# A change to a kernel

A Trainium2 kernel in raw Bass. Each change is traced through the code before it is run; then its result is given, and at the end why.

## The inputs

From the reference program:

~~~python
D_MODEL = 1024
BATCH = 1
SEQ = 512
DEPTH = 1
NSA_HEADS = 8
NSA_KV_HEADS = 2
NSA_GROUP = NSA_HEADS // NSA_KV_HEADS
HEAD_DIM = 64
CMP_BLOCK = 32
CMP_STRIDE = 16
CMP_HIDDEN = 256
SEL_BLOCK = 64
SEL_TOPK = 8
WINDOW = 256
WIN_QBLOCK = 128
FORCE_SCORE = 1.0e4
RET_HEADS = 4
RET_QK_DIM = 64
RET_V_DIM = 128
RET_CHUNK = 128
D_FF = 4 * D_MODEL
ROPE_THETA = 10000.0
EPS = 1e-6
NEG_INF = -1.0e30
NSA_Q_DIM = NSA_HEADS * HEAD_DIM
NSA_KV_DIM = NSA_KV_HEADS * HEAD_DIM
NSA_GATE_DIM = 3 * NSA_HEADS
RET_QK_WIDTH = RET_HEADS * RET_QK_DIM
RET_V_WIDTH = RET_HEADS * RET_V_DIM
MIX_WIDTH = NSA_Q_DIM + RET_V_WIDTH
IN_SIZES = [NSA_Q_DIM, NSA_KV_DIM, NSA_KV_DIM, NSA_KV_DIM, NSA_KV_DIM, NSA_KV_DIM, NSA_KV_DIM,
            NSA_GATE_DIM, RET_QK_WIDTH, RET_QK_WIDTH, RET_V_WIDTH, RET_V_WIDTH]
IN_WIDTH = sum(IN_SIZES)
MLSTM_HEADS = 4
MLSTM_WIDTH = D_MODEL
MLSTM_VDIM = MLSTM_WIDTH // MLSTM_HEADS
MLSTM_QKDIM = MLSTM_VDIM // 2
MLSTM_CONV = 4
MLSTM_CHUNK = 64
def setup_inputs(seed=0):
    out = dict(first_inputs(seed))
    for name, value in second_inputs(seed + 1).items():
        if name != "x":
            out[name + "_2"] = value
    return out
def setup_inputs(seed=0):
    import zlib
    import numpy as np
    out = dict(_drawn_inputs(seed))
    spreads = {}
    factors = {'q_norm_w': 8.0,
     'k_norm_w': 8.0,
     'cmp_pe_k': 30.894,
     'cmp_pe_v': 7.093,
     'ret_norm_w': 3.652}
    for name, (base, spread) in spreads.items():
        noise = np.random.default_rng([zlib.crc32(name.encode()), seed]).standard_normal(out[name].shape)
        drawn = base * np.exp(spread * noise) if base else spread * noise
        out[name] = __import__('jax').numpy.asarray(drawn.astype(out[name].dtype))
    for name, factor in factors.items():
        out[name] = (out[name] * factor).astype(out[name].dtype)
    return out
~~~

## The kernel

This version passes the check below. Parts that the changes do not touch are left out, as marked.

~~~python
import math
from contextlib import ExitStack
import numpy as np
import concourse.bass as bass
from concourse import mybir
F32 = mybir.dt.float32
F32R = mybir.dt.float32r
ALU = mybir.AluOpType
ACT = mybir.ActivationFunctionType
AX = mybir.AxisListType.X
P = 128
S = 512
NT = S // P
D = 1024
DC = D // P
TILE_BLOCKS = 16
# ... lines 17 to 21 left out
ML_H, ML_DK, ML_DV = 4, 128, 256
S5_PAIRS, S5_G, S5_C = 16, 32, 16
IF_ROWS = 36
STEPS, RUN = 8, 64
# ... lines 26 to 35 left out
SPILLED = [f"{nm}{n}" for nm in ("xm", "om", "ga", "gb") for n in range(DC)]
# ... lines 37 to 68 left out
CHUNKS = plan_chunks()
INDEX = {name: g for g, (name, _) in enumerate(CHUNKS)}
FIRST_BLOCK = np.concatenate([[0], np.cumsum([k for _, k in CHUNKS])]).tolist()
NTILES = FIRST_BLOCK[-1] // TILE_BLOCKS
assert FIRST_BLOCK[-1] % TILE_BLOCKS == 0
def last_tile(g):
    return (FIRST_BLOCK[g + 1] - 1) // TILE_BLOCKS
# ... lines 76 to 122 left out
def build(nc, d, out):
    ctx = ExitStack()
    with ctx:
        sems = {}
        def sem(name):
            if name not in sems:
                sems[name] = ctx.enter_context(nc.semaphore(name))
            return sems[name]
# ... lines 131 to 136 left out
        def at(name, shape, off, dt=F32):
            return nc.alloc_sbuf_tensor_at(name, shape, dt, offset=off)
# ... lines 139 to 149 left out
        offB = region(32768)
# ... lines 151 to 158 left out
        mod = new("mod", [P, 48])
# ... lines 160 to 170 left out
        Fb = [new(f"F{i}", [P, S]) for i in range(2)]
# ... lines 172 to 229 left out
        offC = cur[0]
# ... lines 231 to 245 left out
        prod = at("prod", [P, S5_PAIRS, STEPS, S5_C], offY + 8192)
        U = at("U", [P, 4, STEPS, RUN], offX8)
        xs = [at("xs_re", [P, S5_PAIRS, RUN], offX8), at("xs_im", [P, S5_PAIRS, RUN], offX8 + 4096)]
        UG = at("UG", [P, S5_G, RUN], offC)
        YC = at("YC", [P, 4, STEPS, RUN], offB)
        GE = [at(f"GE{i}", [P, S], offB + 12288 + 2048 * i) for i in range(2)]
        zz = [at(f"zz{i}", [P, S5_PAIRS // 2, RUN], offC + 8192 + 2048 * i) for i in range(4)]
        YG = at("YG", [P, S5_G, RUN], offR)
        TOEP = at("TOEP", [P, STEPS, S], offB)
        TOEG = at("TOEG", [P, S5_G, P], offB + 16384)
        crib = [at("crb", [P, S5_PAIRS, 2 * S5_C], offB + 8192), at("cib", [P, S5_PAIRS, 2 * S5_C], offB + 10240)]
# ... lines 257 to 263 stand in the diff
        wif = at("wif", [P, DC, IF_ROWS], 227552)
        IF = at("IF", [P, S], offY)
        gr = [at("gr", [P, S], offY + 14336), Fb[1]]
# ... lines 267 to 280 left out
        gates = rest("gates", [P, 3, 2, S])
        GB = rest("GB", [P, 2, D])
# ... lines 283 to 285 left out
        G1b = rest("G1b", [P, D])
# ... lines 287 to 297 left out
        u_runs = nc.dram_tensor("u_runs", (S, S), F32, kind="Internal").ap()
        y_runs = nc.dram_tensor("y_runs", (S, S), F32, kind="Internal").ap()
        gain_rows = nc.dram_tensor("gain_rows", (2, D), F32, kind="Internal").ap()
        spill = nc.dram_tensor("spill", (len(SPILLED), P, S), F32, kind="Internal").ap()
# ... lines 302 to 314 left out
        def full(name):
            pool, b, k = product[name]
            return sem(f"full_{pool}{b}"), k
        def taken(name):
            pool, b, k = product[name]
            return sem(f"free_{pool}{b}"), k
        def bank_of(name):
            pool, b, _ = product[name]
            return pools[pool][b]
# ... lines 324 to 329 left out
            def due(self, name, k=1):
                self.waited[name] = self.waited.get(name, 0) + k
                return self.waited[name]
        @block.tensor
        def _(pe):
# ... lines 335 to 361 left out
            def gemm_pair(names):
                two = [bank("G") for _ in names]
                for k in range(DC):
                    pe.wait_ge(sem("A_ready"), T.due("A_ready"))
# ... lines 366 to 670 left out
                pe.wait_ge(sem("ug_in"), T.due("ug_in", 16 * STEPS))
# ... lines 672 to 803 left out
        def _(act):
            A = Count()
            split = [0]
            def hi_upto(t):
                while split[0] <= min(t, NTILES - 1):
                    n = split[0]
                    if n in gated_tiles:
                        act.wait_ge(sem("tile_gated"), gated_tiles.index(n) + 1)
                    else:
                        act.wait_ge(sem(f"raw_in{n % RAW}"), 16 * (n // RAW + 1))
                    if n >= 2:
                        pool, b, k = product[CHUNKS[last_chunk_of_tile(n - 2)][0]]
                        act.wait_ge(sem(f"full_{pool}{b}"), k)
                    act.activation(whi[n % 2][:], raw[n % RAW][:], ACT.Copy).then_inc(sem("hi_split"), 1)
                    split[0] += 1
            def take(name):
                t = last_tile(INDEX[name]) + 1
                if 2 <= t < NTILES and last_chunk_of_tile(t - 2) == INDEX[name]:
                    t -= 1
                hi_upto(t)
                act.wait_ge(*full(name))
                return bank_of(name)
# ... lines 826 to 913 left out
            for c, n in enumerate(WIN):
# ... lines 915 to 924 left out
                if c >= 4:
                    old = WIN[c - 4]
                    if old in ROPED:
                        act.wait_ge(sem("roped"), ROPED.index(old) + 1)
                    elif old in TURNED:
                        act.wait_ge(*full(f"turn_{old}"))
                if n in NORMED:
                    if NORMED.index(n):
                        act.wait_ge(*full(f"ssq_{NORMED[NORMED.index(n) - 1]}"))
# ... lines 934 to 1027 left out
            normed_out(2, last_tile(INDEX["dn3.1.1"]) + 1)
            def win_back(q):
                x, m = divmod(q, 4)
# ... lines 1031 to 1038 stand in the diff
                    act.wait_ge(*full("if"))
                    ps = bank_of("if")
                    act.activation(IF[0:IF_ROWS], ps[0:IF_ROWS], ACT.Identity, bias=p_("b_if", rows=IF_ROWS))
                    act.activation(gr[0][0:IF_ROWS], ps[64:64 + IF_ROWS], ACT.Copy).then_inc(taken("if")[0], 1)
                ps = take(f"us{c}")
                act.activation(U[:, c].rearrange("p j n -> p n j"), ps[:].rearrange("p (n j) -> p n j", j=STEPS),
# ... lines 1045 to 1047 left out
                if c == 2:
                    act.wait_ge(*full("kcols"))
# ... lines 1050 to 1073 stand in the diff
                        act.wait_ge(*full(f"ein{x}.{half}"))
                act.wait_ge(sem("toep_zero"), A.due("toep_zero"))
                act.wait_ge(sem("toep_in"), A.due("toep_in", 16 * STEPS))
                for q in range(4):
                    gs = slice(8 * q, 8 * q + 8)
                    act.activation(TOEG[:, gs, :].rearrange("p g (j c) -> p g j c", j=STEPS),
                                   TOEP[:, :, P * q:P * q + P].rearrange("p j (g c) -> p g j c", g=8),
                                   ACT.Copy).then_inc(sem("toep_ready"), 1)
            def runs_out():
# ... lines 1083 to 1097 stand in the diff
                    act.wait_ge(sem("ys_ready"), c - 1)
                act.activation(GE[c % 2][:].rearrange("p (n j) -> p n j", j=STEPS), YC[:, c].rearrange("p j n -> p n j"),
# ... lines 1100 to 1106 left out
            def head_in(h):
                for c in range(2):
                    act.wait_ge(*full(f"v{h}.{c}"))
                    ps = bank_of(f"v{h}.{c}")
# ... lines 1111 to 1114 left out
            def head_decay(h):
                act.wait_ge(sem("nb_ready"), A.due("nb_ready"))
                nb = bank_of(f"nb{h}")
                for j in range(NT):
# ... lines 1119 to 1124 left out
                    act.activation(E[h % 2][:, TRI[j]:TRI[j] + P], NBd[:, j, :], ACT.Exp,
                                          bias=AEC[:, 0, j, h:h + 1]).then_inc(sem("e_ready"), 1)
# ... lines 1127 to 1133 stand in the diff
                act.activation(sd[:], sd[:], ACT.Sqrt).then_inc(sem("sd_ready"), 1)
                act.wait_ge(sem("sd_ready"), A.did("sd_ready"))
            def head_rows(h):
# ... lines 1137 to 1139 left out
                for i in range(NT):
                    n = f"mn{h}.{i}"
                    act.activation(H[:, i, :], bank_of(n)[:, 0:ML_DV], ACT.Identity, scale=sd[:, i:i + 1],
                                   bias=nmr[:, i:i + 1]).then_inc(taken(n)[0], 1)
            def head_high(h):
                for c in range(2):
                    act.wait_ge(sem("hf_out"), A.due("hf_out"))
                    act.activation(Bhi[:, 2 * h + c], Fb[c][:], ACT.Copy).then_inc(sem("hf_hi"), 1)
# ... lines 1148 to 1150 left out
            def load_xm(h):
                for c in range(2):
                    q = SPILLED.index(f"xm{2 * h + c}")
                    spilled(q)
                    act.dma_start(XM[h % 2][:, c, 3:3 + S], spill[q]).then_inc(sem(f"xm_in{h % 2}"), 16)
            def load_so(h):
                if h >= 2:
                    act.wait_ge(sem("so_used"), h - 1)
                for c in range(2):
                    q = SPILLED.index(f"om{2 * h + c}")
                    spilled(q)
                    act.dma_start(SO[h % 2][:, c], spill[q]).then_inc(sem(f"so_in{h % 2}"), 16)
            for k, name in enumerate(SPILLED + [""]):
                if k - 4 in HEAD_AT:
                    h = HEAD_AT.index(k - 4)
                    head_root(h)
                    hi_upto(last_tile(INDEX[name]) + 1)
                    head_rows(h)
                if name:
                    ps = take(name)
# ... lines 1171 to 1173 left out
                    act.activation(stage[k % 3][:], ps[:], ACT.Sigmoid if kind == "om" else ACT.Identity,
                                   bias=p_(f"b_{kind}", n)).then_inc(taken(name)[0], 1)
# ... lines 1176 to 1183 stand in the diff
                    act.wait_ge(sem("act_step"), A.did("act_step"))
                    act.activation(gr[0][32:36], gr[0][32:36], ACT.Ln, bias=1.0).then_inc(sem("if_a"), 1)
# ... lines 1186 to 1196 left out
                if k == 10:
                    act.wait_ge(*full("aec"))
                    ps = bank_of("aec")
                    act.activation(AEC[:].rearrange("p a b c -> p (a b c)"), ps[:, 0:32], ACT.Copy).then_inc(taken("aec")[0], 1)
                if k == 10:
                    for q in range(4):
                        act.wait_ge(*full(f"yrun{q}"))
# ... lines 1204 to 1211 stand in the diff
                    gelus(0 if k == 15 else 2)
                    gelus(1 if k == 15 else 3)
                for h, b in enumerate(HEAD_AT):
                    if k == b + 6:
                        head_high(h)
                    if k == b:
# ... lines 1218 to 1223 stand in the diff
                            load_xm(h + 2)
                    if k == b + 2:
                        load_so(h)
                    if k == b + 4 and h < ML_H - 1:
                        silus(h + 1)
            hi_upto(last_tile(INDEX["gv0"]) + 1)
            head_high(ML_H - 1)
            for n in range(DC):
                for x, nm, fn, bias in [(1, "gv", ACT.Copy, None), (2, "gg", ACT.Sigmoid, None),
                                        (0, "md", ACT.Copy, None)]:
                    ps = take(f"{nm}{n}")
                    if x == 1 and n == 0:
                        act.wait_ge(sem("conv_done"), ML_H)
                        act.wait_ge(*full(f"v{ML_H - 1}.1"))
# ... lines 1238 to 1240 left out
                    act.activation(G8[x][:], ps[:], fn, **kw).then_inc(taken(f"{nm}{n}")[0], 1)
                    if x == 2:
                        act.wait_ge(sem(f"gates_in{n % 3}"), 32 * (n // 3 + 1))
                        act.activation(gates[:, n % 3], gates[:, n % 3], ACT.Sigmoid).then_inc(sem("gates_ready"), 1)
# ... lines 1245 to 1278 left out
        def _(pool):
            def low_parts(a, b):
                with pool.Fori(0, (b - a) // 2) as pair:
                    for slot in range(2):
                        pool.wait_ge(sem("hi_split"), pair * 2 + (a + slot + 1))
                        for q in range(4):
                            part = slice(512 * q, 512 * q + 512)
                            pool.tensor_tensor(wlo[slot][:, part], raw[slot][:, part], rd(whi[slot][:, part]),
                                               ALU.subtract).then_inc(sem("lo_split"), 1)
            def low_part(t):
                pool.wait_ge(sem("hi_split"), t + 1)
                for q in range(4):
                    part = slice(512 * q, 512 * q + 512)
                    pool.tensor_tensor(wlo[t % 2][:, part], raw[t % RAW][:, part], rd(whi[t % 2][:, part]),
                                       ALU.subtract).then_inc(sem("lo_split"), 1)
# ... lines 1294 to 1300 left out
            n_ahead = last_tile(INDEX["wout.0.0"]) + 1
            low_parts(0, n_ahead - n_ahead % 2)
            if n_ahead % 2:
                low_part(n_ahead - 1)
            for u in range(len(UNITS)):
# ... lines 1306 to 1312 stand in the diff
        def _(dve):
# ... lines 1314 to 1316 left out
                dve.bn_stats(st4[:, i, x, :], X[:, i, x * S:(x + 1) * S]).then_inc(sem("dve_step"), 1)
                dve.wait_ge(sem("dve_step"), v.did("dve_step"))
# ... lines 1319 to 1321 left out
                    ins.then_inc(sem("dve_step"), 1)
                    dve.wait_ge(sem("dve_step"), v.did("dve_step"))
# ... lines 1324 to 1330 left out
                    ins.then_inc(sem("dve_step"), 1)
                    dve.wait_ge(sem("dve_step"), v.did("dve_step"))
# ... lines 1333 to 1335 left out
            def all_parts(s):
                for k in range(DC):
                    n = f"xT{s}.{k}"
                    if s < 2:
# ... lines 1340 to 1343 left out
                        dve.sem_inc(sem("A_ready"), 1)
# ... lines 1345 to 1368 left out
                    ins.then_inc(sem("dve_step"), 1)
                    dve.wait_ge(sem("dve_step"), v.did("dve_step"))
# ... lines 1371 to 1379 left out
            def split_to(hi, lo, f, name):
                dve.tensor_copy(hi, f).then_inc(sem("dve_step"), 1)
                dve.wait_ge(sem("dve_step"), v.did("dve_step"))
                tt(lo, f, rd(hi), ALU.subtract).then_inc(sem(name), 1)
# ... lines 1384 to 1396 left out
            def rope_chunk(n, c):
# ... lines 1398 to 1405 left out
                tt(o, f[:], rope[:, 0], ALU.mult).then_inc(sem("dve_step"), 1)
                dve.wait_ge(sem("dve_step"), v.did("dve_step"))
                tt(Fb[0][:], ps[:], rope[:, 1], ALU.mult).then_inc(taken(f"rot_{n}")[0], 1)
                dve.wait_ge(*taken(f"rot_{n}"))
                tt(o, o, Fb[0][:], ALU.add).then_inc(sem("roped"), 1)
# ... lines 1411 to 1431 left out
            def cmp_scores(i):
# ... lines 1433 to 1440 left out
                dve.tensor_reduce(m8[0][:], c[:], AX, ALU.max).then_inc(sem("dve_step"), 1)
                dve.wait_ge(sem("dve_step"), v.did("dve_step"))
                tt(c[:], c[:], m8[0][:].unsqueeze(2).to_broadcast([P, HEADS, NCMP_PAD]), ALU.subtract).then_inc(sem("cs_ready"), 1)
# ... lines 1444 to 1448 left out
                dve.tensor_reduce(m8[1][:], c[:], AX, ALU.add).then_inc(sem("dve_step"), 1)
                dve.wait_ge(sem("dve_step"), v.did("dve_step"))
                dve.reciprocal(m8[2][:], m8[1][:]).then_inc(sem("dve_step"), 1)
                dve.wait_ge(sem("dve_step"), v.did("dve_step"))
                tt(m8[3][:], m8[2][:], GT[:, i, 0:8], ALU.mult)
                tt(c[:], c[:], m1, ALU.mult).then_inc(sem("dve_step"), 1)
                dve.wait_ge(sem("dve_step"), v.did("dve_step"))
# ... lines 1456 to 1481 left out
                dve.bn_stats(st4[:, NT - 1, 0, :], ps[:, (NT - 1) * P:]).then_inc(sem("dve_step"), 1)
                dve.wait_ge(sem("dve_step"), v.did("dve_step"))
                for i in range(NT - 1):
                    dve.bn_aggr(mv[:, i, :], st4[:, i, 0, :])
                dve.bn_aggr(mv[:, NT - 1, :], st4[:, NT - 1, 0, :]).then_inc(sem("dve_step"), 1)
                dve.wait_ge(sem("dve_step"), v.did("dve_step"))
# ... lines 1488 to 1490 left out
                dve.reciprocal(sd[:], sd[:]).then_inc(sem("dve_step"), 1)
                dve.wait_ge(sem("dve_step"), v.did("dve_step"))
# ... lines 1493 to 1523 left out
                    dve.reciprocal(RS[:], RS[:]).then_inc(sem("dve_step"), 1)
                    dve.wait_ge(sem("dve_step"), v.did("dve_step"))
# ... lines 1526 to 1578 left out
                dve.tensor_copy(Bhi[:, 0:4, cols], o4).then_inc(sem("dve_step"), 1)
                dve.wait_ge(sem("dve_step"), v.did("dve_step"))
# ... lines 1581 to 1615 left out
            def ada_tile():
# ... lines 1617 to 1621 left out
                dve.tensor_tensor_reduce(junk[:], adaw[t % 3][:], cB[:], 1.0, 0.0, ALU.mult, ALU.add,
                                                mod[:, t:t + 1]).then_inc(sem("ada_used"), 1)
# ... lines 1624 to 1629 left out
            def s5_angles():
                dve.wait_ge(sem("s5_a"), v.due("s5_a"))
                tt(c16(1), lre, c16(0), ALU.mult).then_inc(sem("dve_step"), 1)
                dve.wait_ge(sem("dve_step"), v.did("dve_step"))
                tt(c16(2), lim, c16(0), ALU.mult).then_inc(sem("s5_d"), 1)
                dve.wait_ge(sem("s5_d"), v.did("s5_d"))
                ts(c16(8), c16(2), 1.0 / (2 * math.pi), ROUND, ALU.mult, ALU.add).then_inc(sem("dve_step"), 1)
                dve.wait_ge(sem("dve_step"), v.did("dve_step"))
                ts(c16(8), c16(8), ROUND, None, ALU.subtract).then_inc(sem("dve_step"), 1)
                dve.wait_ge(sem("dve_step"), v.did("dve_step"))
# ... lines 1640 to 1643 left out
                    stt(c16(2), c16(8), -k, c16(2), ALU.mult, ALU.add).then_inc(sem("dve_step"), 1)
                    dve.wait_ge(sem("dve_step"), v.did("dve_step"))
                ts(c16(5), c16(2), math.pi - 1e-6, -math.pi + 1e-6, ALU.min, ALU.max).then_inc(sem("dve_step"), 1)
                dve.wait_ge(sem("dve_step"), v.did("dve_step"))
                stt(c16(6), c16(5), -1.0, c16(5), ALU.mult, ALU.max).then_inc(sem("dve_step"), 1)
                dve.wait_ge(sem("dve_step"), v.did("dve_step"))
                ts(c16(6), c16(6), -1.0, math.pi / 2, ALU.mult, ALU.add).then_inc(sem("s5_d"), 1)
                dve.wait_ge(sem("s5_d"), v.did("s5_d"))
            def s5_factors():
                dve.wait_ge(sem("s5_a"), v.due("s5_a", 3))
                tt(ar1, mag, co, ALU.mult).then_inc(sem("dve_step"), 1)
                dve.wait_ge(sem("dve_step"), v.did("dve_step"))
                ts(ar1, ar1, 1.0, None, ALU.subtract).then_inc(sem("dve_step"), 1)
                dve.wait_ge(sem("dve_step"), v.did("dve_step"))
                tt(ai, mag, si, ALU.mult).then_inc(sem("dve_step"), 1)
                dve.wait_ge(sem("dve_step"), v.did("dve_step"))
                tt(den, lre, lre, ALU.mult).then_inc(sem("dve_step"), 1)
                dve.wait_ge(sem("dve_step"), v.did("dve_step"))
                tt(t1, lim, lim, ALU.mult).then_inc(sem("dve_step"), 1)
                dve.wait_ge(sem("dve_step"), v.did("dve_step"))
                tt(den, den, t1, ALU.add).then_inc(sem("dve_step"), 1)
                dve.wait_ge(sem("dve_step"), v.did("dve_step"))
                dve.reciprocal(den, den).then_inc(sem("dve_step"), 1)
                dve.wait_ge(sem("dve_step"), v.did("dve_step"))
                for z, (a, b_, op) in ((zr, (ar1, ai, ALU.add)), (zi, (ai, ar1, ALU.subtract))):
                    tt(t1, a, lre, ALU.mult).then_inc(sem("dve_step"), 1)
                    dve.wait_ge(sem("dve_step"), v.did("dve_step"))
                    tt(t2, b_, lim, ALU.mult).then_inc(sem("dve_step"), 1)
                    dve.wait_ge(sem("dve_step"), v.did("dve_step"))
                    tt(z, t1, t2, op).then_inc(sem("dve_step"), 1)
                    dve.wait_ge(sem("dve_step"), v.did("dve_step"))
                    tt(z, z, den, ALU.mult).then_inc(sem("dve_step"), 1)
                    dve.wait_ge(sem("dve_step"), v.did("dve_step"))
                dve.tensor_copy(pw[:, 0, 0], co).then_inc(sem("dve_step"), 1)
                dve.wait_ge(sem("dve_step"), v.did("dve_step"))
                dve.tensor_copy(pw[:, 0, 1], si).then_inc(sem("dve_step"), 1)
                dve.wait_ge(sem("dve_step"), v.did("dve_step"))
            def s5_squares(m0, m1):
                for m in range(m0, m1):
                    tt(t1, pw[:, m, 0], pw[:, m, 0], ALU.mult).then_inc(sem("dve_step"), 1)
                    dve.wait_ge(sem("dve_step"), v.did("dve_step"))
                    tt(t2, pw[:, m, 1], pw[:, m, 1], ALU.mult).then_inc(sem("dve_step"), 1)
                    dve.wait_ge(sem("dve_step"), v.did("dve_step"))
                    tt(pw[:, m + 1, 0], t1, t2, ALU.subtract).then_inc(sem("dve_step"), 1)
# ... lines 1688 to 1694 left out
            def powers():
                def times(dst, src, q):
# ... lines 1697 to 1700 left out
                    u, w_ = (dbl[x][:, 0:n, 0:16] for x in range(2))
# ... lines 1702 to 1704 left out
                    tt(w_, a_i, q_r, ALU.mult).then_inc(sem("dve_step"), 1)
                    dve.wait_ge(*step())
                    tt(o_r, o_r, u, ALU.subtract)
                    tt(o_i, o_i, w_, ALU.add).then_inc(sem("dve_step"), 1)
# ... lines 1709 to 1717 left out
            def run_decay():
# ... lines 1719 to 1721 left out
                dve.tensor_copy(dec[:], t1.unsqueeze(2).to_broadcast([P, S5_PAIRS, RUN])).then_inc(sem("dve_step"), 1)
# ... lines 1723 to 1754 left out
            def s5_win(x, part):
# ... lines 1756 to 1763 left out
                else:
                    tt(win[x][:], win[x][:], prod[:], [ALU.subtract, ALU.add][x]).then_inc(sem("dve_step"), 1)
# ... lines 1766 to 1768 left out
            def s5_out(h):
                shape = [P, S5_PAIRS // 2, STEPS, S5_C]
                ks = slice(8 * h, 8 * h + 8)
                p_r, p_i = (apw[:, 1:STEPS + 1, y, ks].rearrange("p t k -> p k t").unsqueeze(3).to_broadcast(shape)
                            for y in range(2))
                c_r, c_n = (cri[y][:, ks].unsqueeze(2).to_broadcast(shape) for y in range(2))
# ... lines 1775 to 1786 stand in the diff
                if n == 1:
                    s5_angles()
                elif n == 2:
                    s5_factors()
                elif 3 <= n < 7:
                    s5_squares(2 * n - 6, 2 * n - 4)
                elif n == 7:
                    powers()
                elif n == 8:
                    run_decay()
                elif n == 9:
# ... lines 1798 to 1801 left out
            for g, kg in enumerate(FF1_GROUPS):
                for j in range(kg):
# ... lines 1804 to 1809 left out
                    tt(Blo[:, j], r[:], rd(Bhi[:, j]), ALU.subtract).then_inc(sem("B_ready"), 1)
# ... lines 1811 to 1835 left out
            tt(mod[:], mod[:], p_("bada", 0, 48), ALU.add).then_inc(sem("dve_step"), 1)
            dve.wait_ge(sem("dve_step"), v.did("dve_step"))
            for a in (8, 16, 32, 40):
                ts(mod[:, a:a + 8], mod[:, a:a + 8], 1.0, None, ALU.add).then_inc(sem("dve_step"), 1)
                dve.wait_ge(sem("dve_step"), v.did("dve_step"))
            dve.sem_inc(sem("mod_ready"), 1)
            rows_of("dn3", 2)
            dve.wait_ge(sem("s5_in"), v.due("s5_in", 80))
            ts(crib[1][:], crib[1][:], -1.0, None, ALU.mult).then_inc(sem("cri_ready"), 1)
# ... lines 1845 to 1852 stand in the diff
            ins.then_inc(sem("toep_zero"), 1)
            dve.wait_ge(sem("toep_zero"), v.did("toep_zero"))
# ... lines 1855 to 1860 stand in the diff
                ts(CA[:, 0], XM[h % 2][:, 0, 0:S], p_("cw", 4 * k), p_("cb", k), ALU.mult, ALU.add)
# ... lines 1862 to 1870 left out
                dve.sem_inc(sem("conv_done"), 1)
            def gate_rows(part):
# ... lines 1873 to 1883 left out
                elif part == 2:
                    dve.wait_ge(sem("if_a"), v.due("if_a"))
                    tt(gr[1][32:36, :], gr[1][32:36, :], gr[0][32:36, :], ALU.subtract).then_inc(sem("dve_step"), 1)
# ... lines 1887 to 1890 left out
                else:
                    dve.wait_ge(sem("if_a"), v.due("if_a"))
                    tt(gr[1][0:4, :], i_, gr[0][0:4, :], ALU.subtract).then_inc(sem("dve_step"), 1)
# ... lines 1894 to 1896 left out
                    stt(gr[0][0:4, :], gr[0][0:4, :], -1.0, i_, ALU.mult, ALU.subtract).then_inc(sem("if_d"), 1)
# ... lines 1898 to 1900 left out
            def run_states(half):
# ... lines 1902 to 1914 left out
                tt(z1, z1, s1, ALU.subtract).then_inc(sem("dve_step"), 1)
# ... lines 1916 to 1931 left out
            dve.wait_ge(sem("u_out"), v.due("u_out", 64))
# ... lines 1933 to 1949 left out
            def conv_out(h):
                for c in range(2):
                    dve.wait_ge(sem("cs2_ready"), v.due("cs2_ready"))
                    if h and c == 0:
                        dve.wait_ge(*full(f"mk{h - 1}"))
                    dve.tensor_copy(XCh[:, c], CA[:, c]).then_inc(sem("dve_step"), 1)
                    dve.wait_ge(sem("dve_step"), v.did("dve_step"))
                    tt(XCl[:, c], CA[:, c], rd(XCh[:, c]), ALU.subtract).then_inc(sem("xc_ready"), 1)
# ... lines 1958 to 1964 left out
            def weighted(h):
                for j in range(NT):
                    n = S - j * P
                    a = TRI[j]
                    dve.wait_ge(*full(f"ms{h}.{j}"))
                    ps = bank_of(f"ms{h}.{j}")
                    dve.wait_ge(sem("e_ready"), v.due("e_ready"))
                    tt(W[:, a:a + n], ps[:, 0:n], E[h % 2][:, a:a + n], ALU.mult).then_inc(taken(f"ms{h}.{j}")[0], 1)
                    dve.wait_ge(*taken(f"ms{h}.{j}"))
# ... lines 1974 to 2004 left out
            def head_out(h):
                dve.wait_ge(sem(f"so_in{h % 2}"), v.due(f"so_in{h % 2}", 32))
                for c in range(2):
# ... lines 2008 to 2010 left out
                    stt(Fb[c][:], ps[:], p_("mg", k), SO[h % 2][:, c], ALU.mult, ALU.mult).then_inc(taken(f"hT{h}.{c}")[0], 1)
# ... lines 2012 to 2014 left out
            def head_low(h):
                for c in range(2):
                    k = 2 * h + c
                    dve.wait_ge(sem("hf_hi"), v.due("hf_hi"))
                    tt(Blo[:, k], Fb[c][:], rd(Bhi[:, k]), ALU.subtract).then_inc(sem("B_ready"), 1)
# ... lines 2020 to 2039 left out
            for n in range(DC):
                dve.wait_ge(*taken(f"md{n}"))
                dve.wait_ge(sem("gates_ready"), v.due("gates_ready"))
                tt(Y[:, n], G8[0][:], gates[:, n % 3, 0], ALU.mult).then_inc(sem("dve_step"), 1)
# ... lines 2044 to 2046 left out
                tt(G8[1][:], G8[1][:], gates[:, n % 3, 1], ALU.mult).then_inc(sem("dve_step"), 1)
# ... lines 2048 to 2052 left out
                if n == 5:
                    dve.wait_ge(sem("gain_in"), v.due("gain_in", 16))
                if n >= 5:
                    gate_tile(n - 5, [0] if n < 7 else [1], G1b)
            def centred(i):
                x = X[:, i, :]
                stt(x, x, mv[:, i, 0:1], GB[:, 0], ALU.subtract, ALU.mult).then_inc(sem("dve_step"), 1)
# ... lines 2060 to 2064 left out
            def gained(i):
                x = X[:, i, :]
                stt(x, x, sd[:, i:i + 1], GB[:, 1], ALU.mult, ALU.add).then_inc(sem("x_final"), 1)
                dve.wait_ge(sem("x_final"), v.did("x_final"))
            def again(i):
                x = X[:, i, :]
                dve.scalar_tensor_tensor(x, x, sd[:, i:i + 1], GB[:, 1], ALU.mult, ALU.add,
                                         accum_out=tot[:, i:i + 1]).then_inc(sem("x_final"), 1)
                dve.wait_ge(sem("x_final"), v.did("x_final"))
# ... lines 2074 to 2085 left out
            dve.wait_ge(sem("gb_in"), v.due("gb_in", 32))
# ... lines 2087 to 2100 left out
            for g, kg in enumerate(FF2_GROUPS):
                for j in range(kg):
# ... lines 2103 to 2115 left out
                    if k == 7:
                        dve.wait_ge(sem("gain_in"), v.due("gain_in", 16))
# ... lines 2118 to 2123 left out
                if g == 2:
                    dve.wait_ge(sem("gb_in"), v.due("gb_in", 32))
# ... lines 2126 to 2134 left out
        def _(sp):
            L = Count()
            def tiles(a, b):
                pairs = (b - a) // 2
                if a >= RAW and pairs > 2:
                    with sp.Fori(0, pairs) as pair:
                        for x in range(2):
                            slot = (a + x) % RAW
                            sp.wait_ge(sem("lo_split"), pair * 8 + 4 * (a + x - RAW + 1))
                            sp.dma_start(raw[slot][:], d["ws"][bass.ds(pair * 2 + (a + x), 1)]
                                         .rearrange("o p n -> (o p) n")).then_inc(sem(f"raw_in{slot}"), 16)
                    a += 2 * pairs
                for t in range(a, b):
                    if t >= RAW:
                        sp.wait_ge(sem("lo_split"), 4 * (t - RAW + 1))
                    sp.dma_start(raw[t % RAW][:], d["ws"][t]).then_inc(sem(f"raw_in{t % RAW}"), 16)
# ... lines 2151 to 2161 left out
            for w, nm in enumerate(("w1k", "w1v")):
                sp.dma_start(w1[w][:], d[nm].rearrange("p (a b) -> p a b", a=16)).then_inc(sem("w1_in"), 16)
            sp.wait_ge(sem("norm_rows"), L.due("norm_rows", NT))
            sp.dma_start(rope[:], d["rope"].rearrange("p (a b) -> p a b", a=2)).then_inc(sem("rope_tab"), 16)
            n_win = last_tile(INDEX[WIN[-1]]) + 3
            for x, (t, nm) in enumerate(((w2k, "w2k"), (w2v, "w2v"))):
                sp.dma_start(t[:], d[nm].rearrange("p (a b) -> p a b", a=2)).then_inc(sem("w2_in"), 16)
# ... lines 2169 to 2179 left out
            sp.wait_ge(sem("mix_done"), L.due("mix_done"))
            sp.dma_start(cB[:], d["c"].partition_broadcast(P)).then_inc(sem("cB_in"), 16)
            for k in range(DC):
                sp.wait_ge(*full(f"xT1.{k}"))
            sp.dma_start(wif[:], d["wif"].rearrange("p (k n) -> p k n", k=DC)).then_inc(sem("wif_in"), 16)
# ... lines 2185 to 2194 left out
            n_ff1 = last_tile(INDEX["dn3.1.1"]) + 3
            tiles(n_out + 24, n_ff1)
            for k in range(DC):
# ... lines 2198 to 2201 left out
                sp.dma_start(crib[x][:], d[["creb", "cimb"][x]].rearrange("p (a b) -> p a b", a=16))\
                  .then_inc(sem("s5_in"), 16)
# ... lines 2204 to 2229 stand in the diff
                sp.dma_start(GB[:, x], d[nm].partition_broadcast(P)).then_inc(sem("gb_in"), 16)
            tiles(n_mix, n_mix + 2)
            for k in range(DC):
                sp.wait_ge(*full(f"xT3.{k}"))
            sp.dma_start(G2b[:], gain_rows[1].partition_broadcast(P)).then_inc(sem("gain_in"), 16)
            tiles(n_mix + 2, NTILES)
            ov = out.rearrange("(i p) n -> i p n", p=P)
            for i in range(NT):
                sp.wait_ge(sem("x_final"), NT + i + 1)
# ... lines 2239 to 2361 left out
~~~

## The check

Each version is built for the chip and then run in the instruction-level simulator with its race detector on. The run must end, and the outputs must be finite and agree with the reference within bounds. A version can fail by a data race, a semaphore race, a deadlock, NaN or inf, wrong values, a read of memory that it has not written, or a refusal by the build. The simulator fills memory that was never written with NaN and refuses most reads of bytes that still belong to an earlier tile.

## Change 1, to the kernel above

~~~diff
--- before.py
+++ after.py
@@ -257,7 +257,7 @@
         wint = [at("wint_re", [P, S5_PAIRS, P], offB + 16384), at("wint_im", [P, S5_PAIRS, P], offB + 24576)]
         cri = [at("cre", [P, S5_PAIRS, S5_C], offY + 2048), at("cim", [P, S5_PAIRS, S5_C], offY + 3072)]
         stage = [at(f"stage{i}", [P, S], offY + 4096 + 2048 * i) for i in range(3)]
-        prod2 = at("prod2", [P, S5_PAIRS // 2, STEPS, S5_C], offB)
+        prod2 = [at(f"prod2{i}", [P, S5_PAIRS // 2, STEPS, S5_C], (offB, offC + 8192)[i]) for i in range(2)]
         cur[0] = offR
         YShi, YSlo = rest("YShi", [P, 4, S], F32R), rest("YSlo", [P, 4, S], F32R)
         assert cur[0] == offU
@@ -1031,8 +1031,6 @@
                 act.wait_ge(*full(f"wt{q}"))
                 act.activation(wint[x][:, 4 * m:4 * m + 4, :], bank_of(f"wt{q}")[:].rearrange("p (k s) -> p k s", k=4),
                                ACT.Copy).then_inc(taken(f"wt{q}")[0], 1)
-            runs = u_runs.rearrange("(g c) (j n) -> j c g n", c=S5_C, j=STEPS)
-            y_of_step = y_runs.rearrange("(g c) (j n) -> j c g n", c=S5_C, j=STEPS)
             act.wait_ge(sem("up_used"), sum(FF1_GROUPS))
             for c in range(4):
                 if c == 2:
@@ -1050,24 +1048,7 @@
                     act.activation(stage[2][:], bank_of("kcols")[:], ACT.Copy).then_inc(taken("kcols")[0], 1)
                 act.wait_ge(*taken(f"us{c}"))
                 act.dma_start(u_runs[c * P:(c + 1) * P, :], U[:, c].rearrange("p j n -> p (j n)")).then_inc(sem("u_out"), 16)
-            def runs_in():
-                act.wait_ge(*full("kcols"))
-                for q in range(8):
-                    act.wait_ge(*full(f"wt{q}"))
-                act.wait_ge(sem("u_out"), A.due("u_out", 64))
-                for j in range(STEPS):
-                    lo = S5_C * (STEPS - 1 - j)
-                    act.dma_start(UG[lo:lo + S5_C, :, :], runs[j]).then_inc(sem("ug_in"), 16)
             hi_upto(last_tile(INDEX["us3"]) + 1)
-            runs_in()
-            for x, m in enumerate((16, 40)):
-                act.dma_start(gain_rows[x].rearrange("(k p) -> p k", p=P), mod[:, m:m + 8],
-                              allow_slow_non_contiguous=True).then_inc(sem("gain_out"), 16)
-            def toeplitz_in():
-                act.wait_ge(sem("krows_ready"), A.due("krows_ready"))
-                for j in range(STEPS):
-                    act.dma_start(TOEP[S5_C * (STEPS - 1 - j):P, j, :], Fb[0][0:S5_C * (j + 1), :])\
-                       .then_inc(sem("toep_in"), 16)
             def toeplitz_groups():
                 for half in range(2):
                     for x in range(2):
@@ -1083,15 +1064,6 @@
                 for q in range(4):
                     act.activation(YG[:].rearrange("p (k x) n -> p x k n", x=2)[:, q % 2, 8 * (q // 2):8 * (q // 2) + 8], bank_of(f"yrun{q}")[:].rearrange("p (g n) -> p g n", g=8),
                                    ACT.Copy).then_inc(taken(f"yrun{q}")[0], 1)
-                for q in range(4):
-                    act.wait_ge(*taken(f"yrun{q}"))
-                for j in range(STEPS):
-                    act.dma_start(y_of_step[j], YG[S5_C * j:S5_C * j + S5_C, :, :]).then_inc(sem("y_out"), 16)
-            def y_back():
-                act.wait_ge(sem("y_out"), A.due("y_out", 16 * STEPS))
-                for c in range(4):
-                    act.dma_start(YC[:, c].rearrange("p j n -> p (j n)"), y_runs[c * P:(c + 1) * P, :])\
-                       .then_inc(sem(f"yc_in{c}"), 16)
             def gelus(c):
                 act.wait_ge(sem(f"yc_in{c}"), 16)
                 if c >= 2:
@@ -1127,7 +1099,9 @@
                     act.wait_ge(sem("e_ready"), A.did("e_ready"))
             def head_qk(h):
                 for x, n in enumerate((f"mq{h}", f"mk{h}")):
-                    ps = take(n)
+                    hi_upto(last_tile(INDEX[n]))
+                    act.wait_ge(*full(n))
+                    ps = bank_of(n)
                     act.activation(QK[:, x], ps[:], ACT.Copy, scale=[ML_DK ** -0.5, 1.0][x]).then_inc(taken(n)[0], 1)
             def head_root(h):
                 act.wait_ge(sem("rvar_ready"), A.due("rvar_ready"))
@@ -1176,8 +1150,6 @@
                 if k:
                     act.wait_ge(*taken(SPILLED[k - 1]))
                     act.dma_start(spill[k - 1], stage[(k - 1) % 3][:]).then_inc(sem(f"spilled{(k - 1) % 3}"), 16)
-                if k == 0:
-                    toeplitz_in()
                 if k == 1:
                     act.wait_ge(sem("if_d"), A.due("if_d"))
                     act.activation(gr[0][32:36], gr[0][32:36], ACT.Exp, scale=-1.0).then_inc(sem("act_step"), 1)
@@ -1204,8 +1176,6 @@
                     load_xm(0)
                     load_xm(1)
                     runs_out()
-                if k == 13:
-                    y_back()
                 if k == 11:
                     silus(0)
                 if k in (15, 20):
@@ -1218,6 +1188,7 @@
                         head_in(h)
                     if k == b + 1:
                         head_qk(h)
+                        hi_upto(last_tile(INDEX[f"mk{h}"]) + 1)
                         head_decay(h)
                         if h < ML_H - 2:
                             act.wait_ge(sem("conv_done"), h + 1)
@@ -1306,7 +1277,25 @@
                 gated(u)
             if n_ahead % 2:
                 low_part(n_ahead)
-            low_parts(n_ahead + n_ahead % 2, NTILES - NTILES % 2)
+            t = last_tile(INDEX["dn3.1.1"]) + 2
+            low_parts(n_ahead + n_ahead % 2, t - t % 2)
+            if t % 2:
+                low_part(t - 1)
+            pool.wait_ge(sem("A_ready"), 3 * DC)
+            low_part(t)
+            a = t + 1 + (t + 1) % 2
+            if a > t + 1:
+                low_part(t + 1)
+            t = last_tile(INDEX["mix.1.1"]) + 1
+            low_parts(a, t - t % 2)
+            if t % 2:
+                low_part(t - 1)
+            pool.wait_ge(sem("x_final"), NT)
+            low_part(t)
+            a = t + 1 + (t + 1) % 2
+            if a > t + 1:
+                low_part(t + 1)
+            low_parts(a, NTILES - NTILES % 2)
             if NTILES % 2:
                 low_part(NTILES - 1)
         @block.vector
@@ -1775,12 +1764,12 @@
                 for x, (u, w_, op) in enumerate(((p_r, p_i, ALU.add), (p_i, p_r, ALU.subtract))):
                     o = cout[x][h][:]
                     tt(o, c_r, u, ALU.mult)
-                    tt(prod2[:], c_n, w_, ALU.mult).then_inc(sem("dve_step"), 1)
+                    tt(prod2[h][:], c_n, w_, ALU.mult).then_inc(sem("dve_step"), 1)
                     dve.wait_ge(*step())
                     if x == 0:
-                        ins = tt(o, o, prod2[:], ALU.add)
+                        ins = tt(o, o, prod2[h][:], ALU.add)
                     else:
-                        ins = tt(o, prod2[:], o, ALU.subtract)
+                        ins = tt(o, prod2[h][:], o, ALU.subtract)
                     ins.then_inc(sem("dve_step"), 1)
                     dve.wait_ge(*step())
             def s5_piece(n):
@@ -1845,8 +1834,7 @@
             ts(cri[1][:], cri[1][:], -1.0, None, ALU.mult).then_inc(sem("cri_ready"), 1)
             dve.wait_ge(sem("cri_ready"), v.did("cri_ready") + 1)
             dve.wait_ge(*full("if"))
-            for h in range(2):
-                s5_out(h)
+            s5_out(0)
             dve.wait_ge(*full("krows"))
             for j in range(STEPS - 1):
                 ins = dve.memset(TOEP[0:S5_C * (STEPS - 1 - j), j, :], 0.0)
@@ -1855,6 +1843,7 @@
             tt(Fb[0][:], bank_of("krows")[:], Fb[1][:], ALU.add).then_inc(taken("krows")[0], 1)
             dve.wait_ge(*taken("krows"))
             dve.sem_inc(sem("krows_ready"), 1)
+            s5_out(1)
             def conv(h):
                 dve.wait_ge(sem(f"xm_in{h % 2}"), 32 * (h // 2 + 1))
                 k = 2 * h
@@ -2204,26 +2193,63 @@
             sp.wait_ge(sem("A_ready"), 24)
             sp.dma_start(Fb[1][:], d["skip"]).then_inc(sem("s5_in"), 16)
             n_s5 = last_tile(INDEX[SPILLED[-1]]) + 2
-            tiles(n_ff1, n_s5)
+            tiles(n_ff1, n_ff1 + 3)
+            runs = u_runs.rearrange("(g c) (j n) -> j c g n", c=S5_C, j=STEPS)
+            y_of_step = y_runs.rearrange("(g c) (j n) -> j c g n", c=S5_C, j=STEPS)
+            sp.wait_ge(*full("kcols"))
+            for q in range(8):
+                sp.wait_ge(*full(f"wt{q}"))
+            sp.wait_ge(sem("u_out"), L.due("u_out", 64))
+            for j in range(STEPS):
+                lo = S5_C * (STEPS - 1 - j)
+                sp.dma_start(UG[lo:lo + S5_C, :, :], runs[j]).then_inc(sem("ug_in"), 16)
+            sp.wait_ge(sem("krows_ready"), L.due("krows_ready"))
+            for j in range(STEPS):
+                sp.dma_start(TOEP[S5_C * (STEPS - 1 - j):P, j, :], Fb[0][0:S5_C * (j + 1), :])\
+                  .then_inc(sem("toep_in"), 16)
+            for x, m in enumerate((16, 40)):
+                sp.dma_start(gain_rows[x].rearrange("(k p) -> p k", p=P), mod[:, m:m + 8],
+                             allow_slow_non_contiguous=True).then_inc(sem("gain_out"), 16)
+            tiles(n_ff1 + 3, n_ff1 + 8)
+            for q in range(4):
+                sp.wait_ge(*taken(f"yrun{q}"))
+            for j in range(STEPS):
+                sp.dma_start(y_of_step[j], YG[S5_C * j:S5_C * j + S5_C, :, :]).then_inc(sem("y_out"), 16)
+            sp.wait_ge(sem("y_out"), L.due("y_out", 16 * STEPS))
+            for c in range(4):
+                sp.dma_start(YC[:, c].rearrange("p j n -> p (j n)"), y_runs[c * P:(c + 1) * P, :])\
+                  .then_inc(sem(f"yc_in{c}"), 16)
+            tiles(n_ff1 + 8, n_s5)
             def whole_spill():
                 for x in range(3):
                     sp.wait_ge(sem(f"spilled{x}"), 16 * len(range(x, len(SPILLED), 3)))
             n_heads = n_s5 + 1
             tiles(n_s5, n_heads)
             whole_spill()
+            def gate_loads(n):
+                for x, nm in enumerate(("ga", "gb")):
+                    sp.dma_start(gates[:, n % 3, x], spill[SPILLED.index(f"{nm}{n}")])\
+                      .then_inc(sem(f"gates_in{n % 3}"), 16)
+            sp.wait_ge(sem("conv_done"), ML_H)
+            sp.wait_ge(*full(f"v{ML_H - 1}.1"))
+            sp.wait_ge(*full(f"mk{ML_H - 1}"))
+            gate_loads(0)
+            gate_loads(1)
+            sp.wait_ge(*full(f"ms{ML_H - 1}.{NT - 1}"))
+            gate_loads(2)
             sp.wait_ge(sem("heads_done"), L.due("heads_done"))
-            for x, nm in enumerate(("ln1g", "ln1b")):
-                sp.dma_start(GB[:, x], d[nm].partition_broadcast(P)).then_inc(sem("gb_in"), 16)
-            sp.wait_ge(sem("gain_out"), L.due("gain_out", 32))
-            sp.dma_start(G1b[:], gain_rows[0].partition_broadcast(P)).then_inc(sem("gain_in"), 16)
             n_mix = last_tile(INDEX["mix.1.1"]) + 2
             for n in range(DC):
                 if n >= 3:
                     sp.wait_ge(sem("g8_free"), n - 2)
-                for x, nm in enumerate(("ga", "gb")):
-                    sp.dma_start(gates[:, n % 3, x], spill[SPILLED.index(f"{nm}{n}")])\
-                      .then_inc(sem(f"gates_in{n % 3}"), 16)
+                    gate_loads(n)
                 tiles(n_heads + n, n_heads + n + 1)
+                if n == 2:
+                    sp.wait_ge(sem("gain_out"), L.due("gain_out", 32))
+                    sp.dma_start(G1b[:], gain_rows[0].partition_broadcast(P)).then_inc(sem("gain_in"), 16)
+                elif n in (3, 4):
+                    sp.dma_start(GB[:, n - 3], d[("ln1g", "ln1b")[n - 3]].partition_broadcast(P))\
+                      .then_inc(sem("gb_in"), 16)
             tiles(n_heads + DC, n_mix)
             sp.wait_ge(sem("gb_used"), L.due("gb_used"))
             for x, nm in enumerate(("ln2g", "ln2b")):
~~~

### Trace

1. Hunks in order.
 - `prod2` becomes two buffers, at offB and offC+8192.
 - ACT loses the DMA blocks of `runs_in`, the gain rows, `toeplitz_in`, `runs_out`'s y store and `y_back`, with their waits.
 - `head_qk` replaces `take` by `hi_upto(last_tile)`, and one `hi_upto(last_tile(mk)+1)` is added after it.
 - Pool splits its last `low_parts` and adds waits on `A_ready` (24) and `x_final` (4).
 - DVE's `s5_out(1)` moves behind `krows_ready`.
 - SP takes over the removed DMAs, loads gates 0 to 2 before `heads_done`, and moves G1b and GB into the mix loop at n = 2, 3 and 4.

2. prod2 sizes. [P, 8, 8, 16] fp32 is 4096 bytes. prod2[0] is offB to +4096, inside TOEP (offB to +16384). prod2[1] is offC+8192 to +12288. UG ends at offC+8192 (32·64·4), so there is no overlap with the `ug_in` DMAs. zz0 and zz1 do overlap prod2[1], but zz belongs to the run-state work (`run_states` is defined later on DVE). Each `s5_out` pass ends with `dve.wait_ge(*step())`, so its reads and writes finish before later DVE work starts.

3. Why must `s5_out(1)` not use offB? The TOEP memsets and SP's `toep_in` DMAs write there after `krows_ready`. With h = 1 it uses offC+8192, so that clash is gone. prod2[0] is finished before the memsets by the step wait.

4. Could offC+8192 still hold something that the tensor engine reads? The old `runs_in` waited `full("kcols")` and all eight `wt{q}` before writing offC, which suggests that the `win` arrays lie there (each 8192 bytes, so perhaps offC and offC+8192). Lines 231 to 245 are left out. `s5_out(1)` follows `dve.wait_ge(*full("krows"))`. ACT copies `kcols` into stage[2], apparently the source of krows, which would put kcols first. The Trainium skill's TensorE page states that matmuls start and complete in program order, so everything issued before krows is done. Whether all wt transposes precede krows is in left-out lines; ACT's `win_back` stands ahead of the us loop, which is consistent with it. This remains a small residual risk.

5. Does krows need `s5_out(1)`, which would now be a cycle? `s5_out` increments only `dve_step`, with no signal of its own towards the tensor engine. What PE waits on for krows is left out, but the visible signal before it is `cri_ready`, still raised earlier. Consumers of cout half 1 presumably come through `run_states`, later in DVE order. No cycle is visible.

6. cri for h = 1: offY+2048 to +4096. IF ends at offY+2048 and stage starts at offY+4096, so ACT's IF copy and the stage writes miss it. gr[0] starts at offY+14336. Disjoint.

7. Do the moved input DMAs keep their guards? SP waits kcols, wt0 to wt7 and `u_out` 64 before UG. It waits `krows_ready` before reading Fb[0] and writing TOEP; DVE raises that after waiting for `toep_zero` and for `taken("krows")`. The gain rows read `mod`, written on DVE before `mod_ready`, ahead of `krows_ready` in DVE order with waits between. The DMA page requires the full completion count before a dependent DMA; 64 for four DMAs meets it. U's reuse as xs is still held by DVE's own `u_out` wait of 64.

8. y path. SP waits `taken(f"yrun{q}")` for all four, which ACT raises on writing YG. It stores y_runs, waits `y_out` 128, then loads YC (offB to +8192). That overlaps TOEP, whose readers are the ACT copies raising `toep_ready`, earlier in ACT order than YG. The YC load may now come before k = 13; the printed buffers at offB up to 8192 (prod2[0], TOEP) are dead by then. `gelus` still waits `yc_in{c}` 16. GE at offB+12288 is clear of it.

9. Does SP block on itself? Write L for last_tile(dn3.1.1); n_ff1 = L+3. `low_parts` indexes `raw[slot]` with slot 0 or 1, so RAW is taken as 2. Tiles L+3 to L+5 go first. L+5 needs the low part of L+3, hence hi of L+3. us0 to us3 are 8 blocks each, 32 in all, two tiles, so us3 ends in L+2 and ACT's `hi_upto(last_tile(us3)+1)` reaches L+3. The take of us3 needs no tile beyond L+3. So `u_out` and the three tiles arrive.

10. Next come tiles L+6 to L+10, before the yrun wait. If dn3 ends on a tile edge, xm0 and xm1 lie in L+3, and k = 10 (om2) lies in L+8. Its take asks hi of L+9, which is loaded. L+10 needs the low part of L+8, which ACT splits no later than k = 8 or 9. ACT then reaches yrun at k = 10 without L+11. A mid-tile start puts k = 10 earlier, in L+7. After the YC loads SP goes on with L+11, which k = 13 or so may ask for; nothing in the y path waits on that. Any head chunks interleaved by the left-out plan would shift these numbers, so this margin is not fully certain.

11. Pool partition. `low_parts(n_ahead + n_ahead % 2, t - t % 2)` plus `low_part(t-1)` when t is odd covers up to t-1. Then comes `low_part(t)`. For t = 10, a = 12 and `low_part(11)` fills the odd gap; for t = 11, a = 12 and no gap exists. Each tile appears once, and Fori starts are even, as slots 0 and 1 need. The second split has the same form.

12. Do the Pool waits deadlock? `A_ready` 24 guards tile L+2; the dn3 products use tiles up to L, and low parts through L+1 are done. SP's own `A_ready` 24 wait follows tiles to L+2, which need only the low part of L. `x_final` 4 guards last_tile(mix.1.1)+1; the first norm needs only mix results. SP's last+3 waits for that low part, and the first norm needs ln1 rows that SP has already issued. Clear.

13. `head_qk`. `hi_upto(last_tile(mq))` still splits every tile the product uses. The extra tile is split after mk has been awaited, so the wait inside `hi_upto` for the last chunk of tile n-2 names mk or something earlier. This is safer than `take`, not weaker.

14. Gates early. Slots 0 and 1 wait `conv_done` 4, v3.1 and mk3; slot 2 waits ms3.3 too. `whole_spill()` precedes, so the spill rows have landed. What lies under `gates` is left out; the waits name conv's inputs, the XCh and XCl readers and the QK reader. gv0 on ACT uses `conv_done` and v3.1 for G8. For n = 3 the refill waits `g8_free` 1, the guard used before. gates_in counts are 32 per slot round. SP already waited `heads_done` at this point with the same tiles loaded, so the new waits should be met no later than that, though heads_done's increment is unprinted.

15. G1b and GB. DVE first waits `gain_in` at n = 5; SP issues G1b in trip 2, which needs only tile n_heads+2, that is the low part of n_heads, consumed early in the mix loop. GB is awaited by `gb_in` 32 after the loop; trips 3 and 4 need `g8_free` 1 and 2. No cycle, and the writes are only later than before.

16. Weighing. No printed line shows a fault. The riskiest new access is prod2[1] over offC+8192, closed by DVE's wait on full krows with TensorE's program order; next come the early gates loads, closed by the v3.1, mk3 and ms3.3 waits. A race in left-out aliases is the main remaining possibility. A pass is forecast.

Verdict before the run: it passes the check (chance of passing: 77 in 100).

### Result

The version passed the check. It also gave the right result on a Trainium2 chip.

## Why change 1 passed

A near version failed with a data race:

~~~text
RaceCondition: Single-core race (core 0)
WRITE(TOEP_186) without proper synchronization with prior op WRITE(prod2_197) which is DVE instruction #900, but this WRITE is only synchronized with DVE instructions through #898. The current op is SDMA packets on HWDGE queue of SP (qSPDynamicHW) engines 0,1,2,3,4,5,6,7,8,9,10,11,12,13,14,15 (#136 on engine 0).
Prior Instruction I-12029 : DVE TensorTensor out=[dt.float32@prod2_197_set:[[1024, 128], [1, 1024]]] in=[dt.float32@cim_193_set+128:[[256, 128], [16, 8], [0, 8], [1, 16]], dt.float32@apw_167_set+56:[[288, 128], [1, 8], [32, 8], [0, 16]]] op=AluOpType.mult  update:S[dve_step]++1
[cut]
~~~

From that version to this one:

~~~diff
--- before.py
+++ after.py
@@ -258,5 +258,5 @@
         cri = [at("cre", [P, S5_PAIRS, S5_C], offY + 2048), at("cim", [P, S5_PAIRS, S5_C], offY + 3072)]
         stage = [at(f"stage{i}", [P, S], offY + 4096 + 2048 * i) for i in range(3)]
-        prod2 = at("prod2", [P, S5_PAIRS // 2, STEPS, S5_C], offB)
+        prod2 = [at(f"prod2{i}", [P, S5_PAIRS // 2, STEPS, S5_C], (offB, offC + 8192)[i]) for i in range(2)]
         cur[0] = offR
         YShi, YSlo = rest("YShi", [P, 4, S], F32R), rest("YSlo", [P, 4, S], F32R)
@@ -1765,10 +1765,10 @@
                     o = cout[x][h][:]
                     tt(o, c_r, u, ALU.mult)
-                    tt(prod2[:], c_n, w_, ALU.mult).then_inc(sem("dve_step"), 1)
+                    tt(prod2[h][:], c_n, w_, ALU.mult).then_inc(sem("dve_step"), 1)
                     dve.wait_ge(*step())
                     if x == 0:
-                        ins = tt(o, o, prod2[:], ALU.add)
+                        ins = tt(o, o, prod2[h][:], ALU.add)
                     else:
-                        ins = tt(o, prod2[:], o, ALU.subtract)
+                        ins = tt(o, prod2[h][:], o, ALU.subtract)
                     ins.then_inc(sem("dve_step"), 1)
                     dve.wait_ge(*step())
~~~

The likeliest break is `s5_out(1)`, which now runs after `dve.sem_inc(sem("krows_ready"), 1)`. SP waits on `krows_ready` and then issues the `toep_in` DMAs into `TOEP`, which spans offB to offB+16384. Nothing orders those DMAs after `s5_out(1)`, so its scratch must not lie in `TOEP`.

The near version kept one `prod2` of 4096 bytes at offB. Its message names that pair: the SP queue's `WRITE(TOEP_186)` against the `WRITE(prod2_197)` of DVE #900, with DVE ordered only through #898. The operand `cim_193_set+128` is slice 8 of 16-element rows, so h = 1: the call placed behind the signal.

The line that keeps this version right is `(offB, offC + 8192)[i]`, with `prod2[h]` at each use. Half 1 writes offC+8192 to +12288, outside `TOEP`. `UG`, 32·64·4 = 8192 bytes, ends where it begins, so the `ug_in` DMAs miss it too; zz0 and zz1 alias it. Half 0 still uses offB, but `s5_out(0)` ends with `dve.wait_ge(*step())` before the memsets and the signal.

The rule that unordered writes to the same bytes are a race comes from the check's race detector. The DMA page adds that DMA engines do not wait on semaphores: any wait happens on the issuing sequencer before dispatch, so only the waits that SP makes before issuing the `toep_in` DMAs hold them back.

The trace in hindsight. The forecast was right. Step 3 decided it, with step 2 giving the sizes. One statement in step 3 is false: "The TOEP memsets and SP's `toep_in` DMAs write there after `krows_ready`". Only the DMAs do; the memsets stand before `dve.sem_inc(sem("krows_ready"), 1)` and are awaited through `toep_zero`. The conclusion stands. In step 4, "ACT's `win_back` stands ahead of the us loop" holds for the definition only: the lines between it and that loop contain no call, so the calls come in or after the loop and this gives no support for the order of the wt transposes.

Steps 4, 5, 9, 10 and 14 leaned on left-out lines: what lay at offC+8192, what feeds krows, RAW = 2, the chunk plan, and what `gates` aliases. The result settles that the checked run met no race or deadlock there; it does not prove each guessed reason. The chip gave the right result too, in a run that need not exercise every timing.

To carry over. When work is moved behind a semaphore signal so that a DMA can start sooner, check that every scratch buffer of the moved work lies outside the bytes which that signal lets the DMA write, and add up the aliased offsets in bytes.
